# A change to a kernel

A Trainium2 kernel in raw Bass. Each change is traced through the code before it is run; then its result is given, and at the end why.

## The inputs

From the reference program:

~~~python
D_MODEL = 1024
BATCH = 1
SEQ = 256
DEPTH = 1
DEC_BATCH = 8
DEC_SEQ = 4
PAST_LEN = 256
PAGE_SIZE = 128
N_HEADS = 8
HEAD_DIM = D_MODEL // N_HEADS
N_KV_HEADS = 2
GROUP = N_HEADS // N_KV_HEADS
N_IDX_HEADS = 8
IDX_DIM = 64
TOPK_MAX = 256
Q_BLOCK = 128
D_CONV = D_MODEL
CONV_WIDTH = 31
N_SUBKEYS = 128
N_EXPERTS = N_SUBKEYS * N_SUBKEYS
PEER_HEADS = 8
PEER_KEY_DIM = 256
PEER_HALF = PEER_KEY_DIM // 2
PEER_TOPK = 16
PEER_CHUNK = 256
N_ADA = 6
EPS = 1e-6
NEG_INF = -1e30
SPLITS = (N_HEADS * HEAD_DIM, N_KV_HEADS * HEAD_DIM, N_KV_HEADS * HEAD_DIM,
          N_IDX_HEADS * IDX_DIM, IDX_DIM, N_IDX_HEADS, 2 * D_CONV, 2 * D_MODEL)
D_IN = sum(SPLITS)
F32 = jnp.float32
kernel_name = 'dsa_conformer_peer_adaln_decode_step'
~~~

The reference program's inputs, by name, type and shape:

~~~text
x_prompt: float32 [1, 256, 1024]
x_sample: float32 [8, 4, 1024]
cache_k: float32 [20, 128, 2, 128]
cache_v: float32 [20, 128, 2, 128]
cache_idx_k: float32 [20, 128, 64]
state_conv: float32 [8, 30, 1024]
page_table: int32 [8, 2]
c_prompt: float32 [1, 1024]
c_sample: float32 [8, 1024]
w_ada: float32 [1024, 6144]
b_ada: float32 [6144]
g_norm1: float32 [1024]
g_norm2: float32 [1024]
w_in: float32 [1024, 6216]
g_q: float32 [128]
g_k: float32 [128]
w_o_attn: float32 [1024, 1024]
w_dw: float32 [31, 1024]
b_dw: float32 [1024]
ln_g: float32 [1024]
ln_b: float32 [1024]
w_conv_out: float32 [1024, 1024]
w_out: float32 [1024, 1024]
w_q_peer: float32 [1024, 2048]
sub_keys1: float32 [128, 128]
sub_keys2: float32 [128, 128]
u_emb: float32 [16384, 1024]
v_emb: float32 [16384, 1024]
~~~

## The kernel

This version passes the check below. Parts that the changes do not touch are left out, as marked.

~~~python
from contextlib import ExitStack
import numpy as np
import concourse.bass as bass
from concourse import mybir
P = 128
D = 1024
KC = D // P
TP, NSEQ, TD = 256, 8, 4
TS = NSEQ * TD
T = TP + TS
NQ = TP // P
NT = NQ + 1
NG = 1 + NSEQ
H, KV = 8, 2
HG = H // KV
IH, ID = 8, 64
CW = 31
LEFT = CW - 1
PAGE, NPAGES = 128, 2
PAST = PAGE * NPAGES
PROMPT_TOPK = TP // 4
SAMPLE_TOPK = (PAST + TD) // 4
NSUB, PH, PTOP = 128, 8, 16
EPS = 1e-6
NEG = -1e30
TAKEN = -3e38
R = 4
ADA_COLS = 512
NGRP = 6 * D // ADA_COLS
NFIRST = 2 * D // ADA_COLS
CG = ADA_COLS // P
QK_SCALE = P ** -0.5
IDX_SCALE = ID ** -0.5
HEAD_SCALE = IH ** -0.5
VW = KV * P + IH
CONV = [(kind, k) for k in range(KC) for kind in ("conv_a", "conv_g")]
LINEAR = (CONV[:12] + [("ki", 0)] + [("qi", n) for n in range(4)] + CONV[12:]
# ... lines 38 to 42 left out
TILE, NLIN = {}, NFIRST * R
for key in LINEAR:
    TILE[key] = NLIN
    NLIN += R if key[0] == "ada" else 1
NTILES = NLIN + 2 * NSUB
MIXED = T // 4
BEFORE = 36
SOFTMAX = 20
TURN = BEFORE - R
AFTER = NSUB - MIXED - BEFORE
assert BEFORE % R == 0 and MIXED % R == 0 and AFTER % R == 0 and NSUB % R == 0
def slot_of(c):
    return (NLIN + c) % R
def loads_before(c):
    return (NLIN + c) // R
BANKED = []
for key in LINEAR:
# ... lines 60 to 64 left out
NBANK = 3
BANK = {key: n % NBANK for n, key in enumerate(BANKED)}
ACT_EVAC, n_evac = {}, 0
for key in BANKED:
    if key[0] in ("ki", "qi", "v", "gate_a", "gate_b", "ada", "peer_q"):
        n_evac += 1
        ACT_EVAC[key] = n_evac
    if key[0] in ("k", "q"):
        n_evac += 2
        ACT_EVAC[key] = n_evac
QK = [("k", n) for n in range(KV)] + [("q", n) for n in range(H)]
def tokens(t):
    return (slice(t * P, t * P + P), P) if t < NQ else (slice(TP, T), TS)
def build(nc, a):
    f32, f32r, bf16 = mybir.dt.float32, mybir.dt.float32r, mybir.dt.bfloat16
    i32, u32 = mybir.dt.int32, mybir.dt.uint32
    ALU, ACT, AX = mybir.AluOpType, mybir.ActivationFunctionType, mybir.AxisListType
    with ExitStack() as ctx:
        def sb(name, *shape, dt=f32):
            return ctx.enter_context(nc.sbuf_tensor(name, [P] + list(shape), dt))
        def sem(name):
            return ctx.enter_context(nc.semaphore(name))
# ... lines 87 to 89 left out
        ident = sb("ident", P)
        ones = sb("ones", P)
        iota = sb("iota", P, dt=bf16)
        gnorm = sb("gnorm", 2, KC)
        ring = sb("ring", R, D)
        split = sb("split", 2, 2, D, dt=f32r)
        h2r = sb("h2r", 2, KC * T, dt=f32r)
        pages = sb("pages", NSEQ * NPAGES, dt=i32)
        NBIG = NSUB * T
        big = sb("big", NBIG)
        gate_mat = big[:, :].rearrange("p (i t) -> p i t", t=T)
        class Region:
            def __init__(self, tensor, size):
                self.tensor, self.size, self.at = tensor, size, 0
            def take(self, *shape, dt=None):
                n = int(np.prod(shape))
                v = self.tensor[:, self.at:self.at + n]
                self.at += n
                assert self.at <= self.size, (self.at, self.size)
                if dt is not None:
                    v = v.bitcast(dt)
                names = "abcd"[:len(shape)]
                if len(shape) > 1:
                    v = v.rearrange(f"p ({' '.join(names)}) -> p {' '.join(names)}",
                                    **{c: s for c, s in zip(names[1:], shape[1:])})
                return v
        early = Region(big, NBIG)
        hT = early.take(KC, T)
# ... lines 118 to 149 left out
        rz.at = z_at
# ... lines 151 to 162 left out
        r1.at = KC * T
# ... lines 164 to 180 left out
        ri.at = i_at
# ... lines 182 to 186 left out
        h2 = late.take(KC, T)
# ... lines 188 to 207 left out
        NPARTS = 3
        NHOT = 4
        at = 5 * T // 2
        hot2 = sb("hot2", NHOT, P, dt=bf16)
        hot1 = late_x[:, at:at + NHOT * NPARTS * P // 2].bitcast(bf16)\
            .rearrange("p (s a i) -> p s a i", a=NPARTS, i=P)
        at += NHOT * NPARTS * P // 2
        act = late_x[:, at:at + 2 * T].rearrange("p (s t) -> p s t", t=T)
        assert at + 2 * T <= KC * T
        act_b = late_x[:, 0:R * T].rearrange("p (s t) -> p s t", t=T)
        wr = h2r[:, :, :].rearrange("p a n -> p (a n)")[:, 0:4 * T].rearrange("p (s a t) -> p s a t", a=2, t=T)
        end = Region(big, NBIG)
        xe = end.take(KC, T)
        ye = end.take(KC, T)
        dtmp = end.take(TS)
        act_dram = nc.dram_tensor("act_dram", [NSUB, P, T], f32, kind="Internal").ap()
        x_dram = nc.dram_tensor("x_dram", [P, KC, T], f32, kind="Internal").ap()
        ps = [ctx.enter_context(nc.psum_tensor(f"ps{b}", [P, 512], f32)) for b in range(8)]
        lin, stb, pa = ps[0:NBANK], ps[3], ps[4:8]
        tile_loaded = [sem(f"tile_loaded{s}") for s in range(R)]
        tile_done = sem("tile_done")
# ... lines 229 to 233 left out
        lo_ready = sem("lo_ready")
        hi_used = sem("hi_used")
        act_stored = [sem(f"act_stored{s}") for s in range(2)]
        act_loaded = [sem(f"act_loaded{s}") for s in range(R)]
        x_stored = sem("x_stored")
        x_loaded = sem("x_loaded")
        h2_hi = sem("h2_hi")
        h2_lo = sem("h2_lo")
        wq_hi = sem("wq_hi")
        wq_lo = sem("wq_lo")
        hot_used = sem("hot_used")
        w_hi = sem("w_hi")
        w_lo = sem("w_lo")
        parts_ready = sem("parts_ready")
        conv_stored = sem("conv_stored")
        mask_in = sem("mask_in")
# ... lines 250 to 266 left out
        h_ready = sem("h_ready")
# ... lines 268 to 281 left out
        conv_ready = sem("conv_ready")
# ... lines 283 to 314 left out
        h2_ready = sem("h2_ready")
# ... lines 316 to 330 left out
        def seq(v, n=TD):
            return v.rearrange("p (b t) -> p b t", t=n)
        block = ctx.enter_context(nc.Block())
        @block.sync
        def _(sp):
            def load(n, slot):
                sp.dma_start(ring[:, slot, :], a["stream"][n]).then_inc(tile_loaded[slot], 16)
            for n in range(R):
                load(n, n)
            with sp.Fori(0, (NLIN - R) // R) as g:
                for s in range(R):
                    sp.wait_ge(tile_done, g * R + (s + 1))
                    sp.dma_start(ring[:, s, :], a["stream"][bass.ds(g * R + (R + s), 1)].rearrange("o p n -> (o p) n"))\
                        .then_inc(tile_loaded[s], 16)
            for n in range(NLIN - NLIN % R, NLIN):
                sp.wait_ge(tile_done, n - R + 1)
                load(n, n % R)
            for c in range(R):
                sp.wait_ge(tile_done, NLIN + c - R + 1)
                load(NLIN + c, slot_of(c))
            def load_expert(c, n):
                sp.wait_ge(hi_ready, c + 1)
                sp.wait_ge(lo_ready, c + 1)
                sp.dma_start(ring[:, slot_of(n), :],
                             a["stream"][bass.ds(c + (NLIN + R), 1)].rearrange("o p n -> (o p) n"))\
                    .then_inc(tile_loaded[slot_of(n)], 16)
            def u_turn(g):
                for n in range(R):
                    load_expert(g * R + n, n)
                    sp.wait_ge(gelued, g * R + (n + 1))
                    sp.dma_start(act_dram[bass.ds(g * R + n, 1)].rearrange("o p t -> (o p) t"), act[:, n % 2])\
                        .then_inc(act_stored[n % 2], 16)
# ... lines 363 to 387 left out
        def _(pool):
            pool.dma_start(pages[0:1, :], a["pages"]).then_inc(pages_in, 16)
            nc.gpsimd.memset(zp[:, :, 0:LEFT], 0.0).then_inc(zeroed, 1)
            nc.gpsimd.memset(ones[:, :], 1.0).then_inc(zeroed, 1)
            nc.gpsimd.memset(eps, EPS).then_inc(zeroed, 1)
            pool.wait_ge(mod_turned, 1)
            pool.dma_start(v_w, a["v_w"]).then_inc(vw_in, 16)
            for dst, src in ((dist_w, "dist"), (causal_w, "causal")):
                pool.dma_start(dst, a[src]).then_inc(mask_in, 16)
            pool.wait_ge(pages_in, 16)
            for n in range(NSEQ * NPAGES):
                page = pool.value_load(pages[0:1, n:n + 1], min_val=0, max_val=a["cache_k"].shape[0] - 1)
                for dst, src in ((cache_i[0:ID, n], "cache_i"), (cache_i[ID:P, n], "cache_i"),
                                 (cache_k[:, n].rearrange("p v n -> p (v n)"), "cache_k"), (cache_v[:, n], "cache_v")):
                    pool.dma_start(dst, a[src][bass.ds(page, 1)].rearrange("o p n -> (o p) n")).then_inc(cache_in, 16)
            pool.wait_ge(conv_in, 64)
            taps = 0
            for pair in range(KC // 2):
                ks = slice(2 * pair, 2 * pair + 2)
                def wide(v):
                    return v.unsqueeze(2).unsqueeze(3).to_broadcast([P, 2, NSEQ, TD])
                pool.wait_ge(z_ready, 4 * pair + 4)
# ... lines 410 to 413 left out
                if pair:
                    pool.wait_ge(y_sample, pair)
                nc.gpsimd.tensor_tensor(ys, zs[:, ks, :, 0:TD], wide(wdw[:, ks, 0]), ALU.mult).then_inc(pool_step, 1)
                nc.gpsimd.tensor_tensor(tap[:, 1], zs[:, ks, :, 1:1 + TD], wide(wdw[:, ks, 1]), ALU.mult)\
                    .then_inc(pool_step, 1)
                taps += 2
                for j in range(1, CW):
# ... lines 421 to 424 left out
                    pool.wait_ge(pool_step, taps - (j < CW - 1))
                    nc.gpsimd.tensor_tensor(ys, ys, tap[:, j % 3], ALU.add).then_inc(pool_step, 1)
                    taps += 1
                pool.wait_ge(pool_step, taps)
                nc.gpsimd.tensor_tensor(ys, ys, wide(cvec[:, 0, ks]), ALU.add).then_inc(y_sample, 1)
            pool.wait_ge(y_prompt, KC)
            pool.wait_ge(y_sample, KC // 2)
            pool.wait_ge(conv_stored, 32)
            for dst, src in ((alibi_past, "alibi_past"), (alibi_new[0:TS], "alibi_new"), (own[0:TS], "own")):
                pool.dma_start(dst, a[src]).then_inc(attn_in, 16)
            pool.wait_ge(merged, 1)
            pool.wait_ge(stored, 16 * 4)
            for n in range(2):
                pool.dma_start(sk[:, n], a["sub_keys"][n]).then_inc(peer_in, 16)
            for n in range(2 * PH):
                at = TILE["peer_q", n]
                pool.wait_ge(wq_hi, n + 1)
                if n >= 2:
                    pool.wait_ge(tile_done, at - 1)
                nc.gpsimd.tensor_tensor(split[:, n % 2, 1], ring[:, at % R, :], split[:, n % 2, 0].bitcast(f32),
                                        ALU.subtract).then_inc(wq_lo, 1)
            pool.wait_ge(tile_done, NLIN)
            def cut_low(c, n, used, value=None):
                pool.wait_ge(hi_ready, c + 1)
                if value is not None:
                    pool.wait_ge(used, value)
                nc.gpsimd.tensor_tensor(split[:, n % 2, 1], ring[:, slot_of(n), :], split[:, n % 2, 0].bitcast(f32),
                                        ALU.subtract).then_inc(lo_ready, 1)
            for n in range(R):
                cut_low(n, n, u_done, n - 1 if n >= 2 else None)
# ... lines 455 to 463 left out
        def _(eng):
            def square_all(src, *ready):
                eng.wait_ge(*ready)
                nc.scalar.activation(xn[:, :, :], src[:, :, :], ACT.Square).then_inc(squares, 1)
            def root(value):
                eng.wait_ge(stats, value)
                nc.scalar.activation(rstd, stb[:, 0:T], ACT.Sqrt, bias=eps, scale=1.0 / D).then_inc(stat_r, 1)
            eng.dma_start(cT, a["cT"]).then_inc(inputs, 16)
            eng.dma_start(x[:, :, :], a["xT"]).then_inc(inputs, 16)
            for dst, src in ((ident[:, :], "ident"), (iota_f, "iota"), (gnorm[:, :, :], "gnorm"), (badaT, "badaT")):
                eng.dma_start(dst, a[src]).then_inc(consts, 16)
            for dst, src in ((zs[:, :, :, 0:LEFT], "stateT"), (wdw, "wdw"), (cvec, "cvec"), (qkg, "qkg")):
                eng.dma_start(dst, a[src]).then_inc(conv_in, 16)
            eng.wait_ge(inputs, 32)
            nc.scalar.activation(cs, cT, ACT.Sigmoid).then_inc(c_sig, 1)
# ... lines 479 to 481 left out
            with eng.Fori(0, NFIRST // 2) as g:
                for b in range(2):
                    eng.wait_ge(tile_done, g * (2 * R) + (b + 1) * R)
                    nc.scalar.activation(m_row[:, bass.ds(g * (2 * ADA_COLS) + b * ADA_COLS, ADA_COLS)],
                                         lin[b][0:NG, :], ACT.Copy).then_inc(ada_copied, 1)
            def evac(key, dst, func=ACT.Copy):
                eng.wait_ge(tile_done, TILE[key] + 1)
                nc.scalar.activation(dst, lin[BANK[key]][:, 0:T], func).then_inc(act_evac, 1)
            def qk_root_of(n):
                eng.wait_ge(qk_sums, n + 1)
                nc.scalar.activation(sq_qk[n], stb[:, 0:T], ACT.Sqrt, bias=eps, scale=1.0 / P).then_inc(qk_root, 1)
            for key in BANKED[:BANKED.index(("gate_a", 0))]:
                kind, m = key
                if kind == "conv_g":
                    eng.wait_ge(tile_done, TILE[key] + 1)
                    nc.scalar.activation(sig[:, m], lin[BANK[key]][:, 0:T], ACT.Sigmoid).then_inc(sig_ready, 1)
                elif kind == "ki":
                    evac(key, ki)
# ... lines 500 to 506 left out
                else:
                    n = QK.index(key)
                    evac(key, kT[:, m] if kind == "k" else q[:, m])
                    evac(key, sq_qk[n], ACT.Square)
                    if n:
                        qk_root_of(n - 1)
            qk_root_of(len(QK) - 1)
            for n in range(NQ * IH):
                if n == 6:
                    square_all(y, y_centred, 1)
                if n == 12:
                    root(3)
                if n % 2 == 0:
                    evac(("gate_a", n // 2), ga[:, n // 2], ACT.Sigmoid)
                keys = P * (n // IH + 1)
                eng.wait_ge(idx_prod, n + 1)
                if n >= 2:
                    eng.wait_ge(idx_used, n - 1)
                nc.scalar.activation(relu[:, n % 2, 0:keys], pa[n % 2][:, 0:keys], ACT.Relu, scale=IDX_SCALE)\
                    .then_inc(idx_relu, 1)
# ... lines 527 to 532 left out
                nc.scalar.activation(s_relu[:, :, cols], pa[par][:, 0:256].rearrange("p (m b) -> p m b", m=NPAGES),
                                     ACT.Relu, scale=IDX_SCALE).then_inc(s_relued, 1)
                nc.scalar.activation(n_relu[0:TS, cols], pa[par][0:TS, 256:384], ACT.Relu, scale=IDX_SCALE)\
                    .then_inc(s_relued, 1)
            eng.wait_ge(qk_ready, KV)
            for n in range(KC):
                evac(("gate_b", n), gb[:, n], ACT.Sigmoid)
                if n == 1:
                    eng.wait_ge(y_scaled, KC)
                    nc.scalar.activation(xn[:, :, :], y[:, :, :], ACT.Sigmoid).then_inc(y_sig, 1)
            for n in range(NQ * H + 2):
                if n < NQ * H:
                    keys = P * (n // H + 1)
                    eng.wait_ge(row_max, n + 1)
                    nc.scalar.activation(lg[:, n % 2, 0:keys], lg[:, n % 2, 0:keys], ACT.Exp, bias=stat[:, n, 0:1],
                                         accum_out=stat[:, n, 1:2]).then_inc(exped, 1)
                if 1 <= n <= NQ * H:
# ... lines 550 to 552 left out
                    if m >= 2:
                        eng.wait_ge(mixed, m - 1)
                    nc.scalar.activation(prT[:, m % 2, 0:keys], pa[2][:, 0:keys], ACT.Copy).then_inc(turned_copied, 1)
                if n >= 2:
                    m = n - 2
# ... lines 558 to 560 left out
                if n % 2 == 1 and n < NQ * H:
                    g = n // 2
                    key = ("ada", NFIRST + g)
                    eng.wait_ge(tile_done, TILE[key] + R)
                    if g >= 2:
                        eng.wait_ge(mod_turned, g)
                    nc.scalar.activation(m_row2[:, g % 2], lin[BANK[key]][0:NG, :], ACT.Copy).then_inc(act_evac, 1)
            for g in range(2):
                eng.wait_ge(s_rowmax, g + 1)
# ... lines 570 to 576 left out
            for k in range(KC):
                eng.wait_ge(x1_ready, 3 * k + 3)
                nc.scalar.activation(xn[:, k], x[:, k], ACT.Square).then_inc(squares2, 1)
            eng.wait_ge(x1_ready, 3 * KC)
            eng.dma_start(x_dram, x[:, :, :]).then_inc(x_stored, 16)
            root(4)
            def cut_query(n):
                at = TILE["peer_q", n]
                eng.wait_ge(tile_loaded[at % R], 16 * (at // R + 1))
                if n >= 2:
                    eng.wait_ge(tile_done, at - 1)
                nc.scalar.activation(split[:, n % 2, 0], ring[:, at % R, :], ACT.Copy).then_inc(wq_hi, 1)
            cut_query(0)
            for k in range(KC):
                eng.wait_ge(h2_ready, 3 * k + 3)
                nc.scalar.activation(h2r[:, 0, k * T:(k + 1) * T], h2[:, k], ACT.Copy).then_inc(h2_hi, 1)
            eng.wait_ge(stored, 16 * 4)
            for n in range(2 * PH):
                if n + 1 < 2 * PH:
                    cut_query(n + 1)
                evac(("peer_q", n), qh[:, n])
                if n % 4 == 3:
                    for t in range(NT):
                        m = n // 4 * NT + t
                        rows = tokens(t)[1]
                        eng.wait_ge(pscore, m + 1)
                        nc.scalar.activation(sc[0:rows, t, n - 3:n + 1],
                                             pa[m % 4][0:rows, :].rearrange("p (a b) -> p a b", b=NSUB), ACT.Copy)\
                            .then_inc(pscore_copied, 1)
            def cut_high(c, n, loaded, first=False):
                eng.wait_ge(tile_loaded[slot_of(n)], loaded)
                if not first:
                    eng.wait_ge(hi_used, c - 1)
                    eng.wait_ge(lo_ready, c - 1)
                nc.scalar.activation(split[:, n % 2, 0], ring[:, slot_of(n), :], ACT.Copy).then_inc(hi_ready, 1)
            def gelu(c, n, first=False):
                eng.wait_ge(u_done, c + 1)
                if not first:
                    eng.wait_ge(act_stored[n % 2], 16 * (c // 2))
                nc.scalar.activation(act[:, n % 2], ps[n % 2][:, 0:T], ACT.Gelu_apprx_tanh).then_inc(gelued, 1)
            def first_of(n):
                return 16 * (loads_before(n) + 1)
            eng.wait_ge(x_stored, 16)
            eng.wait_ge(tile_done, NLIN)
            cut_high(0, 0, first_of(0), True)
            for c in range(R):
                cut_high(c + 1, (c + 1) % R, first_of((c + 1) % R) + 16 * ((c + 1) // R), c == 0)
                gelu(c, c, c < 2)
            def turn(g, tokens4):
                for n in range(R):
                    m = (n + 1) % R
                    cut_high(g * R + (n + 1), m, g * 16 + (first_of(m) + 16 * ((n + 1) // R)))
                    eng.wait_ge(u_done, g * R + (n + 1))
                    eng.wait_ge(act_stored[n % 2], g * 32 + 16 * (n // 2))
                    nc.scalar.activation(act[:, n % 2], ps[n % 2][:, 0:T], ACT.Gelu_apprx_tanh).then_inc(gelued, 1)
                    if tokens4:
                        eng.wait_ge(hot_used, g * (2 * R) + 2 * (n + 1 - BEFORE))
                        nc.scalar.activation(gate_mat[:, :, bass.ds(g * (4 * R) + 4 * (n - BEFORE), 4)],
                                             ps[2 + n % 2][:, :].rearrange("p (t i) -> p i t", t=4), ACT.Copy)\
                            .then_inc(gate_copied, 1)
# ... lines 637 to 644 left out
            for n in range(3):
                eng.wait_ge(picks_turned, n + 1)
                nc.scalar.activation(parts[:, n], pa[n][:, 0:T], ACT.Copy).then_inc(picks_copied, 1)
            turn(TURN // R, False)
            eng.wait_ge(parts_ready, 5)
            with eng.Fori(BEFORE // R, (BEFORE + MIXED) // R) as g:
                turn(g, True)
            with eng.Fori((BEFORE + MIXED) // R, NSUB // R) as g:
                turn(g, False)
            def v_turn(g, first=False, last=False):
                for n in range(R):
                    eng.wait_ge(weighted, g * R + (n + 1))
                    if not first or n >= 2:
                        eng.wait_ge(o_done, g * R + (n - 1))
                    nc.scalar.activation(wr[:, n % 2, 0], act_b[:, n], ACT.Copy).then_inc(w_hi, 1)
                    m = (n + 1) % R
                    if not (last and n == R - 1):
                        cut_high(g * R + (NSUB + n + 1), m, g * 16 + (first_of(m) + 16 * (NSUB // R + (n + 1) // R)))
# ... lines 663 to 668 left out
        def _(dve):
            V = nc.vector
            steps = [0]
            def step(ins):
                steps[0] += 1
                ins.then_inc(dve_step, 1)
            def settle(back=0):
                dve.wait_ge(dve_step, steps[0] - back)
            def root(n):
                dve.wait_ge(stat_r, n)
                step(V.reciprocal(rstd, rstd))
                settle()
            def over_chunks(v):
                return v.unsqueeze(1).to_broadcast([P, KC, T])
            def wide(v):
                return v.unsqueeze(2).to_broadcast([P, NSEQ, TD])
            def modulate(src, dst, which, ready):
                for k in range(KC):
                    step(V.tensor_tensor(xn[:, k], src[:, k], rstd, ALU.mult))
                    smp = seq(dst[:, k, TP:T])
                    settle()
                    V.tensor_tensor(smp, seq(xn[:, k, TP:T]), wide(scl[:, which, k, 1:NG]), ALU.mult)\
                        .then_inc(ready, 1)
                    V.tensor_scalar(dst[:, k, 0:TP], xn[:, k, 0:TP], scl[:, which, k, 0:1],
                                    mod[:, 3 * which, k, 0:1], ALU.mult, ALU.add).then_inc(ready, 1)
                    dve.wait_ge(ready, 3 * k + 1)
                    V.tensor_tensor(smp, smp, wide(mod[:, 3 * which, k, 1:NG]), ALU.add).then_inc(ready, 1)
            dve.wait_ge(c_sig, 1)
            V.tensor_tensor(cs, cs, cT, ALU.mult).then_inc(c_silu, 1)
# ... lines 698 to 700 left out
            dve.wait_ge(mod_turned, 1)
            def modulation(turned_rows, lo, hi, w):
                n = (hi - lo) * KC
                step(V.tensor_tensor(mod[:, lo:hi].rearrange("p a k g -> p (a k) g"),
                                     turned_rows[:, 0:n * NG].rearrange("p (a g) -> p a g", g=NG),
                                     badaT[:, lo * KC:hi * KC].unsqueeze(2).to_broadcast([P, n, NG]), ALU.add))
                settle()
                step(V.tensor_scalar(scl[:, w], mod[:, 3 * w + 1], 1.0, None, ALU.add))
                settle()
                step(V.tensor_tensor(scl[:, w], scl[:, w], gnorm[:, w].unsqueeze(2).to_broadcast([P, KC, NG]),
                                     ALU.mult))
                settle()
# ... lines 713 to 716 left out
            for pair in range(KC // 2):
                for k in (2 * pair, 2 * pair + 1):
                    dve.wait_ge(tile_done, TILE["conv_a", k] + 1)
                    dve.wait_ge(sig_ready, k + 1)
                    V.tensor_tensor(zp[:, k, LEFT:], pa[k % 4][:, 0:TP], sig[:, k, 0:TP], ALU.mult)\
# ... lines 722 to 797 left out
            for taken in range(0, SAMPLE_TOPK, 8):
# ... lines 799 to 809 left out
                if taken == 8:
                    dve.wait_ge(y_sig, 1)
                    V.tensor_tensor(y[:, :, :], y[:, :, :], xn[:, :, :], ALU.mult).then_inc(conv_ready, 1)
            settle()
            for t in range(NQ):
# ... lines 815 to 829 left out
            for n in range(KC):
                key = ("conv_out", n)
                dve.wait_ge(tile_done, TILE[key] + 1)
                dve.wait_ge(act_evac, ACT_EVAC["gate_b", n])
                V.tensor_tensor(gb[:, n], lin[BANK[key]][:, 0:T], gb[:, n], ALU.mult).then_inc(gated, 1)
            for n in range(NQ * H + 1):
                if n < NQ * H:
# ... lines 837 to 869 left out
            for g in range(2):
                dve.wait_ge(s_rows, g + 1)
                step(V.tensor_copy(s_row[:, g], pa[2 + g][:, 0:PAST + TS]))
                settle()
                V.tensor_reduce(s_stat[:, g, 0:1], s_row[:, g], AX.X, ALU.max, negate=True).then_inc(s_rowmax, 1)
            for g in range(2):
                dve.wait_ge(s_exped, g + 1)
# ... lines 877 to 886 left out
            for n in range(KC):
                key = ("attn_out", n)
                dve.wait_ge(tile_done, TILE[key] + 1)
                V.tensor_tensor(ga[:, n], lin[BANK[key]][:, 0:T], ga[:, n], ALU.mult).then_inc(gated, 1)
            dve.wait_ge(gated, 2 * KC)
            V.tensor_tensor(ga[:, :, :], ga[:, :, :], gb[:, :, :], ALU.add).then_inc(merged, 1)
            dve.wait_ge(mod_turned, 1 + NGRP - NFIRST)
            modulation(stb, 2, 6, 1)
            def residual(k, src, which, xin, dst, tmp, done):
                V.scalar_tensor_tensor(dst[:, k, 0:TP], src[0], mod[:, which, k, 0:1], xin[:, k, 0:TP],
                                       ALU.mult, ALU.add).then_inc(done, 1)
                V.tensor_tensor(seq(tmp), seq(src[1]), mod[:, which, k, 1:NG].unsqueeze(2).to_broadcast([P, NSEQ, TD]),
                                ALU.mult).then_inc(done, 1)
                dve.wait_ge(done, 3 * k + 2)
                V.tensor_tensor(dst[:, k, TP:T], tmp, xin[:, k, TP:T], ALU.add).then_inc(done, 1)
                dve.wait_ge(done, 3 * k + 3)
            for n in range(KC):
                key = ("out", n)
                dve.wait_ge(tile_done, TILE[key] + 1)
                bank = lin[BANK[key]]
                residual(n, (bank[:, 0:TP], bank[:, TP:T]), 2, x, x, dtmp_early, x1_ready)
            root(3)
            modulate(x, h2, 1, h2_ready)
            for k in range(KC):
                part = slice(k * T, (k + 1) * T)
                dve.wait_ge(h2_hi, k + 1)
                V.tensor_tensor(h2r[:, 1, part], h2[:, k], h2r[:, 0, part].bitcast(f32), ALU.subtract)\
                    .then_inc(h2_lo, 1)
            for grp in range(4):
                dve.wait_ge(pscore_copied, (grp + 1) * NT)
                units = [(t, n) for t in range(NT) for n in range(4 * grp, 4 * grp + 4)]
                nu = len(units)
                def each(fn):
                    for t, n in units:
                        rows = tokens(t)[1]
                        settle(nu - 1)
                        step(fn(rows, t, n))
# ... lines 924 to 951 left out
            for t in range(NT):
                r = tokens(t)[1]
                V.tensor_tensor(tv[0:r, t], tv[0:r, t], gsum[0:r, t, :, 0].unsqueeze(2)
                                .to_broadcast([r, PH, PTOP]), ALU.subtract).then_inc(top_max, 1)
            for t in range(NT):
                r = tokens(t)[1]
# ... lines 958 to 1006 left out
            def one_hot(token, slot):
                col = bass.ds(token, 1)
                V.tensor_scalar(hot2[:, slot], iota[:, :], picked[:, 1, col], None, ALU.is_equal)
                for n in range(NPARTS):
                    last = V.tensor_scalar(hot1[:, slot, n], iota[:, :], picked[:, 0, col], picked[:, 2 + n, col],
                                           ALU.is_equal, ALU.mult)
                return last
            def token_pairs(g, first=False):
                for pair in range(2):
                    if not first:
                        dve.wait_ge(hot_used, g * 2 + (pair - 1))
                    for j in range(2):
                        last = one_hot(g * 4 + (2 * pair + j), 2 * pair + j)
                    last.then_inc(hot_ready, 1)
# ... lines 1021 to 1024 left out
            def weights(g, behind):
                for n in range(R):
                    dve.wait_ge(act_loaded[n], g * 16 + 16)
                    V.tensor_tensor(act_b[:, n], act_b[:, n],
                                    gate_mat[:, bass.ds(g * R + n, 1)].rearrange("p o t -> p (o t)"), ALU.mult)\
                        .then_inc(weighted, 1)
                    if n or behind:
                        low(g * R + (n - 1), (n - 1) % R)
            def low(c, n):
                dve.wait_ge(w_hi, c + 1)
                V.tensor_tensor(wr[:, n % 2, 1], act_b[:, n], wr[:, n % 2, 0].bitcast(f32), ALU.subtract)\
                    .then_inc(w_lo, 1)
# ... lines 1037 to 1045 left out
        def _(pe):
            MM = nc.tensor.matmul
            def sums(src, out, n):
                for k in range(n):
                    last = MM(out[:, 0:T], ones[:, :], src[:, k], start=(k == 0), stop=(k == n - 1))
                return last
            def linear(key, rhs, chunk_ready=None):
                if key[0] == "conv_a":
                    bank = pa[key[1] % 4]
                    if key[1] >= 4:
                        pe.wait_ge(z_ready, 2 * (key[1] - 4) + 2)
                else:
                    bank = lin[BANK[key]]
                    free(BANKED.index(key))
                pe.wait_ge(tile_loaded[TILE[key] % R], 16 * (TILE[key] // R + 1))
                w = ring[:, TILE[key] % R, :].rearrange("p (k m) -> p k m", m=P)
                for k in range(KC):
                    if chunk_ready is not None:
                        pe.wait_ge(chunk_ready, 3 * k + 3)
                    last = MM(bank[:, 0:T], w[:, k], rhs[:, k], start=(k == 0), stop=(k == KC - 1))
                last.then_inc(tile_done, 1)
            def free(n):
                if n < NBANK:
                    return
                kind, m = key = BANKED[n - NBANK]
                if kind == "conv_g":
                    pe.wait_ge(sig_ready, m + 1)
                elif kind in ("conv_out", "attn_out"):
                    pe.wait_ge(gated, m + 1 + (KC if kind == "attn_out" else 0))
                elif kind == "out":
                    pe.wait_ge(x1_ready, 3 * m + 2)
                else:
                    pe.wait_ge(act_evac, ACT_EVAC[key])
            pe.wait_ge(zeroed, 3)
            pe.wait_ge(squares, 1)
            sums(xn, stb, KC).then_inc(stats, 1)
            pe.wait_ge(c_silu, 1)
            def ada_columns(g):
                for b in range(2):
                    for s in range(R):
                        pe.wait_ge(tile_loaded[s], g * 32 + 16 * (b + 1))
                        w = ring[:, s, :].rearrange("p (k m) -> p k m", m=ADA_COLS)
                        for j in range(2):
                            k = 2 * s + j
                            last = MM(lin[b][0:NG, :], cs[:, k], w[:, j], start=(k == 0), stop=(k == KC - 1))
                        last.then_inc(tile_done, 1)
            ada_columns(0)
            with pe.Fori(1, NFIRST // 2) as g:
# ... lines 1094 to 1102 left out
            def qk_sum(n):
                pe.wait_ge(act_evac, ACT_EVAC[QK[n]])
                if n:
                    pe.wait_ge(qk_root, n)
                MM(stb[:, 0:T], ones[:, :], sq_qk[n], start=True, stop=True).then_inc(qk_sums, 1)
            for key in LINEAR[:LINEAR.index(("gate_a", 0))]:
                if key == ("k", 0):
# ... lines 1110 to 1117 left out
                linear(key, hT, h_ready if key == ("conv_a", 0) else None)
                if key in QK[1:]:
                    qk_sum(QK.index(key) - 1)
            pe.wait_ge(z_ready, 2 * KC)
            for n in range(NQ * IH):
                if n % 2 == 0:
                    linear(("gate_a", n // 2), hT)
                if n == 0:
                    qk_sum(len(QK) - 1)
                if n == 2:
                    pe.wait_ge(y_prompt, KC)
                    pe.wait_ge(y_sample, KC // 2)
                    pe.wait_ge(qk_root, len(QK))
# ... lines 1131 to 1153 left out
                          ki[half, TP:T], qi[half, :, TP:T], start=True, stop=True)
            last.then_inc(s_idx_prod, 1)
            pe.wait_ge(s_wi, 2)
            MM(pa[2][:, 0:IH * TS], ones[0:TS, :], wi_diag[0:TS].rearrange("p a b -> p (a b)"), start=True, stop=True)\
                .then_inc(s_wi_prod, 1)
            for n in range(KC):
                linear(("gate_b", n), hT)
                if n == 1:
                    pe.wait_ge(s_summed, 2)
                    for m in range(NPAGES):
                        nc.tensor.transpose(pa[3][0:TS, m * P:(m + 1) * P], s_iscT[:, m], ident[:, :])
                    nc.tensor.transpose(pa[3][0:TS, PAST:PAST + TS], s_iscT[0:TS, NPAGES], ident[0:TS, 0:TS])\
                        .then_inc(s_turned, 1)
# ... lines 1167 to 1177 left out
                last = MM(out, kT[:, kv, TP:T],
                          q[:, kv * HG:(kv + 1) * HG, TP:T].rearrange("p h (b t) -> p h b t", t=TD),
                          start=True, stop=True)
            last.then_inc(s_logits, 1)
            pe.wait_ge(conv_ready, 1)
            for n in range(KC):
                linear(("conv_out", n), y)
            def ada_half(g, part):
                key = ("ada", NFIRST + g)
                if part == 0:
                    free(BANKED.index(key))
                for s in (2 * part, 2 * part + 1):
                    n = TILE[key] + s
                    pe.wait_ge(tile_loaded[n % R], 16 * (n // R + 1))
                    w = ring[:, n % R, :].rearrange("p (k m) -> p k m", m=ADA_COLS)
                    for j in range(2):
                        k = 2 * s + j
                        last = MM(lin[BANK[key]][0:NG, :], cs[:, k], w[:, j], start=(k == 0), stop=(k == KC - 1))
                    last.then_inc(tile_done, 1)
            def ada_turn(g):
                pe.wait_ge(act_evac, ACT_EVAC["ada", NFIRST + g])
                for j in range(CG):
                    at = (g * CG + j) * NG
                    last = nc.tensor.transpose(stb[:, at:at + NG], m_row2[:, g % 2, j * P:(j + 1) * P],
                                               ident[0:NG, 0:NG])
                last.then_inc(mod_turned, 1)
# ... lines 1204 to 1269 left out
                if n < KC:
                    linear(("out", n), ga)
                if n:
                    pe.wait_ge(squares2, n)
                    last = MM(stb[:, 0:T], ones[:, :], xn[:, n - 1], start=(n == 1), stop=(n == KC))
            last.then_inc(stats, 1)
            h_hi, h_lo = (h2r[:, part].rearrange("p (k t) -> p k t", t=T) for part in range(2))
            def query(n):
                key = ("peer_q", n)
                free(BANKED.index(key))
                out = lin[BANK[key]][:, 0:T]
                hi, lo = (split[:, n % 2, part].rearrange("p (k m) -> p k m", m=P) for part in range(2))
                pe.wait_ge(wq_hi, n + 1)
                for k in range(KC):
                    if n == 0:
                        pe.wait_ge(h2_hi, k + 1)
                    MM(out, hi[:, k], h_hi[:, k], start=(k == 0), stop=False)
                pe.wait_ge(wq_lo, n + 1)
                for k in range(KC):
                    MM(out, lo[:, k], h_hi[:, k], start=False, stop=False)
                for k in range(KC):
                    if n == 0:
                        pe.wait_ge(h2_lo, k + 1)
                    last = MM(out, hi[:, k], h_lo[:, k], start=False, stop=(k == KC - 1))
                last.then_inc(tile_done, 1)
            pe.wait_ge(peer_in, 32)
            for n in range(2 * PH):
                query(n)
                if n % 4 == 3:
                    pe.wait_ge(act_evac, ACT_EVAC["peer_q", n])
                    for t in range(NT):
                        m = n // 4 * NT + t
                        cols, rows = tokens(t)
                        if m >= 4:
# ... lines 1304 to 1308 left out
            pe.wait_ge(pscore_copied, 4 * NT)
            def scores(c, n, first=False, gates=None):
                pe.wait_ge(hi_ready, c + 1)
                if not first:
# ... lines 1313 to 1338 left out
            for n in range(R):
                scores(TURN + n, n)
            def gate_tokens(q, n, pair, first=False):
                if pair == 0 and not first:
                    pe.wait_ge(gate_copied, q - 1)
                pe.wait_ge(hot_ready, q * 2 + (pair + 1))
                for s in (2 * pair, 2 * pair + 1):
                    for part in range(NPARTS):
                        last = MM(ps[2 + n % 2][:, s * P:(s + 1) * P], hot2[:, s], hot1[:, s, part],
                                  start=(part == 0), stop=(part == NPARTS - 1))
                last.then_inc(hot_used, 1)
# ... lines 1350 to 1354 left out
            with pe.Fori((BEFORE + MIXED) // R, NSUB // R) as g:
                for n in range(R):
                    scores(g * R + n, n)
            def outputs(c, n, first=False, last=False):
                v = [split[:, n % 2, part].rearrange("p (k m) -> p k m", m=P) for part in range(2)]
                def product(v_part, w_part, start=False, stop=False):
                    for k in range(KC):
                        ins = MM(ps[k][:, 0:T], v[v_part][:, k], wr[:, n % 2, w_part], start=start, stop=stop)
                        if stop:
                            ins.then_inc(bank_done, 1)
                    return ins
# ... lines 1366 to 1390 left out
    key = np.arange(NPAGES)[None, :] * P + p[:, None]
# ... lines 1392 to 1406 left out
    def chunks(m):
        return m.reshape(-1, m.shape[-1] // P, P).transpose(2, 1, 0)
    def cut(w):
        return w.reshape(KC, P, -1, P).transpose(2, 1, 0, 3).reshape(-1, P, D)
# ... lines 1411 to 1421 left out
    for key, n in TILE.items():
# ... lines 1423 to 1445 left out
OUTS = {"yT": (P, KC, T), "kT": (P, KV, T), "v_prompt": (P, NQ, KV * P), "v_sample": (TS, KV * P), "kiT": (ID, T),
        "convpT": (P, KC, LEFT), "convsT": (P, KC, NSEQ, LEFT)}
def kernel(**inputs):
# ... lines 1449 to 1453 left out
    for name, m in arrays.items():
        aps[name] = nc.dram_tensor(f"in_{name}", m.shape, mybir.dt.from_np(m.dtype), kind="ExternalInput").ap()
    for name, shape in OUTS.items():
        aps[name] = nc.dram_tensor(f"out_{name}", shape, mybir.dt.float32, kind="ExternalOutput").ap()
# ... lines 1458 to 1469 left out
~~~

## The check

Each version is built for the chip and then run in the instruction-level simulator with its race detector on. The run must end, and the outputs must be finite and agree with the reference within bounds. A version can fail by a data race, a semaphore race, a deadlock, NaN or inf, wrong values, a read of memory that it has not written, or a refusal by the build. The simulator fills memory that was never written with NaN and refuses most reads of bytes that still belong to an earlier tile. The race detector takes semaphore waits and drains, with what follows from them, as order. Queue order serves between TensorE's matmuls and transposes, except in the row-tile case below; on another engine it does not order a compute instruction's write after an earlier compute instruction's read, whatever the distance. It also counts as data races, when nothing orders them, two engines on one PSUM bank and 32-partition quadrant, reads included; two matmuls from different row tiles of one tiling mode into one bank and quadrant; and two Pool instructions in which different Q7 cores both read or both write the same 16 partitions, the cores being counted from each operand's start partition. A wait on an engine's compute instruction covers its earlier compute instructions. Most reads of SBUF or PSUM bytes last written under another tensor's name are refused, padding included.

## Change 1, to the kernel above

~~~diff
--- before.py
+++ after.py
@@ -72,6 +72,8 @@
     if key[0] in ("k", "q"):
         n_evac += 2
         ACT_EVAC[key] = n_evac
+STAGES = [("gate_a", "gate_b"), ("conv_out",), ("peer_q",)]
+CUT = [key for key in LINEAR if any(key[0] in kinds for kinds in STAGES)]
 QK = [("k", n) for n in range(KV)] + [("q", n) for n in range(H)]
 def tokens(t):
     return (slice(t * P, t * P + P), P) if t < NQ else (slice(TP, T), TS)
@@ -93,7 +95,7 @@
         gnorm = sb("gnorm", 2, KC)
         ring = sb("ring", R, D)
         split = sb("split", 2, 2, D, dt=f32r)
-        h2r = sb("h2r", 2, KC * T, dt=f32r)
+        rhs_parts = sb("h2r", 2, KC * T, dt=f32r)
         pages = sb("pages", NSEQ * NPAGES, dt=i32)
         NBIG = NSUB * T
         big = sb("big", NBIG)
@@ -215,7 +217,7 @@
         act = late_x[:, at:at + 2 * T].rearrange("p (s t) -> p s t", t=T)
         assert at + 2 * T <= KC * T
         act_b = late_x[:, 0:R * T].rearrange("p (s t) -> p s t", t=T)
-        wr = h2r[:, :, :].rearrange("p a n -> p (a n)")[:, 0:4 * T].rearrange("p (s a t) -> p s a t", a=2, t=T)
+        wr = rhs_parts[:, :, :].rearrange("p a n -> p (a n)")[:, 0:4 * T].rearrange("p (s a t) -> p s a t", a=2, t=T)
         end = Region(big, NBIG)
         xe = end.take(KC, T)
         ye = end.take(KC, T)
@@ -237,10 +239,10 @@
         act_loaded = [sem(f"act_loaded{s}") for s in range(R)]
         x_stored = sem("x_stored")
         x_loaded = sem("x_loaded")
-        h2_hi = sem("h2_hi")
-        h2_lo = sem("h2_lo")
-        wq_hi = sem("wq_hi")
-        wq_lo = sem("wq_lo")
+        rhs_hi = sem("rhs_hi")
+        rhs_lo = sem("rhs_lo")
+        lin_hi = sem("lin_hi")
+        lin_lo = sem("lin_lo")
         hot_used = sem("hot_used")
         w_hi = sem("w_hi")
         w_lo = sem("w_lo")
@@ -400,6 +402,9 @@
                 for dst, src in ((cache_i[0:ID, n], "cache_i"), (cache_i[ID:P, n], "cache_i"),
                                  (cache_k[:, n].rearrange("p v n -> p (v n)"), "cache_k"), (cache_v[:, n], "cache_v")):
                     pool.dma_start(dst, a[src][bass.ds(page, 1)].rearrange("o p n -> (o p) n")).then_inc(cache_in, 16)
+            pool.wait_ge(rhs_hi, KC)
+            nc.gpsimd.tensor_tensor(rhs_parts[:, 1], hT[:, :, :].rearrange("p k t -> p (k t)"), rhs_parts[:, 0].bitcast(f32),
+                                    ALU.subtract).then_inc(rhs_lo, KC)
             pool.wait_ge(conv_in, 64)
             taps = 0
             for pair in range(KC // 2):
@@ -432,17 +437,25 @@
             pool.wait_ge(conv_stored, 32)
             for dst, src in ((alibi_past, "alibi_past"), (alibi_new[0:TS], "alibi_new"), (own[0:TS], "own")):
                 pool.dma_start(dst, a[src]).then_inc(attn_in, 16)
+            def low_tiles(kinds):
+                for n, key in enumerate(CUT):
+                    if key[0] in kinds:
+                        pool.wait_ge(lin_hi, n + 1)
+                        if n >= 2:
+                            pool.wait_ge(tile_done, TILE[CUT[n - 2]] + 1)
+                        nc.gpsimd.tensor_tensor(split[:, n % 2, 1], ring[:, TILE[key] % R, :],
+                                                split[:, n % 2, 0].bitcast(f32), ALU.subtract).then_inc(lin_lo, 1)
+            low_tiles(STAGES[0])
+            for k in range(KC):
+                pool.wait_ge(rhs_hi, KC + k + 1)
+                nc.gpsimd.tensor_tensor(rhs_parts[:, 1, k * T:(k + 1) * T], y[:, k],
+                                        rhs_parts[:, 0, k * T:(k + 1) * T].bitcast(f32), ALU.subtract).then_inc(rhs_lo, 1)
+            low_tiles(STAGES[1])
             pool.wait_ge(merged, 1)
             pool.wait_ge(stored, 16 * 4)
             for n in range(2):
                 pool.dma_start(sk[:, n], a["sub_keys"][n]).then_inc(peer_in, 16)
-            for n in range(2 * PH):
-                at = TILE["peer_q", n]
-                pool.wait_ge(wq_hi, n + 1)
-                if n >= 2:
-                    pool.wait_ge(tile_done, at - 1)
-                nc.gpsimd.tensor_tensor(split[:, n % 2, 1], ring[:, at % R, :], split[:, n % 2, 0].bitcast(f32),
-                                        ALU.subtract).then_inc(wq_lo, 1)
+            low_tiles(STAGES[2])
             pool.wait_ge(tile_done, NLIN)
             def cut_low(c, n, used, value=None):
                 pool.wait_ge(hi_ready, c + 1)
@@ -487,6 +500,18 @@
             def evac(key, dst, func=ACT.Copy):
                 eng.wait_ge(tile_done, TILE[key] + 1)
                 nc.scalar.activation(dst, lin[BANK[key]][:, 0:T], func).then_inc(act_evac, 1)
+            def cut_tile(key):
+                n, at = CUT.index(key), TILE[key]
+                eng.wait_ge(tile_loaded[at % R], 16 * (at // R + 1))
+                if n >= 2:
+                    eng.wait_ge(tile_done, TILE[CUT[n - 2]] + 1)
+                nc.scalar.activation(split[:, n % 2, 0], ring[:, at % R, :], ACT.Copy).then_inc(lin_hi, 1)
+            def cut_rhs(src, ready, each):
+                for k in range(KC):
+                    if k == 0 or each:
+                        eng.wait_ge(ready, max(1, each * (k + 1)))
+                    nc.scalar.activation(rhs_parts[:, 0, k * T:(k + 1) * T], src[:, k], ACT.Copy).then_inc(rhs_hi, 1)
+            cut_rhs(hT, h_ready, 3)
             def qk_root_of(n):
                 eng.wait_ge(qk_sums, n + 1)
                 nc.scalar.activation(sq_qk[n], stb[:, 0:T], ACT.Sqrt, bias=eps, scale=1.0 / P).then_inc(qk_root, 1)
@@ -511,12 +536,14 @@
                     if n:
                         qk_root_of(n - 1)
             qk_root_of(len(QK) - 1)
+            cut_tile(("gate_a", 0))
             for n in range(NQ * IH):
                 if n == 6:
                     square_all(y, y_centred, 1)
                 if n == 12:
                     root(3)
                 if n % 2 == 0:
+                    cut_tile(CUT[n // 2 + 1])
                     evac(("gate_a", n // 2), ga[:, n // 2], ACT.Sigmoid)
                 keys = P * (n // IH + 1)
                 eng.wait_ge(idx_prod, n + 1)
@@ -536,10 +563,15 @@
                     .then_inc(s_relued, 1)
             eng.wait_ge(qk_ready, KV)
             for n in range(KC):
+                cut_tile(CUT[KC + n + 1])
                 evac(("gate_b", n), gb[:, n], ACT.Sigmoid)
                 if n == 1:
                     eng.wait_ge(y_scaled, KC)
                     nc.scalar.activation(xn[:, :, :], y[:, :, :], ACT.Sigmoid).then_inc(y_sig, 1)
+            eng.wait_ge(tile_done, TILE["gate_b", KC - 1] + 1)
+            cut_rhs(y, conv_ready, 0)
+            for n in range(1, KC):
+                cut_tile(("conv_out", n))
             for n in range(NQ * H + 2):
                 if n < NQ * H:
                     keys = P * (n // H + 1)
@@ -580,20 +612,13 @@
             eng.wait_ge(x1_ready, 3 * KC)
             eng.dma_start(x_dram, x[:, :, :]).then_inc(x_stored, 16)
             root(4)
-            def cut_query(n):
-                at = TILE["peer_q", n]
-                eng.wait_ge(tile_loaded[at % R], 16 * (at // R + 1))
-                if n >= 2:
-                    eng.wait_ge(tile_done, at - 1)
-                nc.scalar.activation(split[:, n % 2, 0], ring[:, at % R, :], ACT.Copy).then_inc(wq_hi, 1)
-            cut_query(0)
-            for k in range(KC):
-                eng.wait_ge(h2_ready, 3 * k + 3)
-                nc.scalar.activation(h2r[:, 0, k * T:(k + 1) * T], h2[:, k], ACT.Copy).then_inc(h2_hi, 1)
+            cut_tile(("peer_q", 0))
+            eng.wait_ge(tile_done, TILE["conv_out", KC - 1] + 1)
+            cut_rhs(h2, h2_ready, 3)
             eng.wait_ge(stored, 16 * 4)
             for n in range(2 * PH):
                 if n + 1 < 2 * PH:
-                    cut_query(n + 1)
+                    cut_tile(("peer_q", n + 1))
                 evac(("peer_q", n), qh[:, n])
                 if n % 4 == 3:
                     for t in range(NT):
@@ -909,9 +934,9 @@
             modulate(x, h2, 1, h2_ready)
             for k in range(KC):
                 part = slice(k * T, (k + 1) * T)
-                dve.wait_ge(h2_hi, k + 1)
-                V.tensor_tensor(h2r[:, 1, part], h2[:, k], h2r[:, 0, part].bitcast(f32), ALU.subtract)\
-                    .then_inc(h2_lo, 1)
+                dve.wait_ge(rhs_hi, 2 * KC + k + 1)
+                V.tensor_tensor(rhs_parts[:, 1, part], h2[:, k], rhs_parts[:, 0, part].bitcast(f32), ALU.subtract)\
+                    .then_inc(rhs_lo, 1)
             for grp in range(4):
                 dve.wait_ge(pscore_copied, (grp + 1) * NT)
                 units = [(t, n) for t in range(NT) for n in range(4 * grp, 4 * grp + 4)]
@@ -1076,6 +1101,27 @@
                     pe.wait_ge(x1_ready, 3 * m + 2)
                 else:
                     pe.wait_ge(act_evac, ACT_EVAC[key])
+            h_hi, h_lo = (rhs_parts[:, part].rearrange("p (k t) -> p k t", t=T) for part in range(2))
+            def linear_cut(key):
+                n = CUT.index(key)
+                stage, = (i for i, kinds in enumerate(STAGES) if key[0] in kinds)
+                first = n == 0 or CUT[n - 1][0] not in STAGES[stage]
+                free(BANKED.index(key))
+                out = lin[BANK[key]][:, 0:T]
+                hi, lo = (split[:, n % 2, part].rearrange("p (k m) -> p k m", m=P) for part in range(2))
+                pe.wait_ge(lin_hi, n + 1)
+                for k in range(KC):
+                    if first:
+                        pe.wait_ge(rhs_hi, stage * KC + k + 1)
+                    MM(out, hi[:, k], h_hi[:, k], start=(k == 0), stop=False)
+                pe.wait_ge(lin_lo, n + 1)
+                for k in range(KC):
+                    MM(out, lo[:, k], h_hi[:, k], start=False, stop=False)
+                for k in range(KC):
+                    if first:
+                        pe.wait_ge(rhs_lo, stage * KC + k + 1)
+                    last = MM(out, hi[:, k], h_lo[:, k], start=False, stop=(k == KC - 1))
+                last.then_inc(tile_done, 1)
             pe.wait_ge(zeroed, 3)
             pe.wait_ge(squares, 1)
             sums(xn, stb, KC).then_inc(stats, 1)
@@ -1121,7 +1167,7 @@
             pe.wait_ge(z_ready, 2 * KC)
             for n in range(NQ * IH):
                 if n % 2 == 0:
-                    linear(("gate_a", n // 2), hT)
+                    linear_cut(("gate_a", n // 2))
                 if n == 0:
                     qk_sum(len(QK) - 1)
                 if n == 2:
@@ -1157,7 +1203,7 @@
             MM(pa[2][:, 0:IH * TS], ones[0:TS, :], wi_diag[0:TS].rearrange("p a b -> p (a b)"), start=True, stop=True)\
                 .then_inc(s_wi_prod, 1)
             for n in range(KC):
-                linear(("gate_b", n), hT)
+                linear_cut(("gate_b", n))
                 if n == 1:
                     pe.wait_ge(s_summed, 2)
                     for m in range(NPAGES):
@@ -1181,7 +1227,7 @@
             last.then_inc(s_logits, 1)
             pe.wait_ge(conv_ready, 1)
             for n in range(KC):
-                linear(("conv_out", n), y)
+                linear_cut(("conv_out", n))
             def ada_half(g, part):
                 key = ("ada", NFIRST + g)
                 if part == 0:
@@ -1273,28 +1319,9 @@
                     pe.wait_ge(squares2, n)
                     last = MM(stb[:, 0:T], ones[:, :], xn[:, n - 1], start=(n == 1), stop=(n == KC))
             last.then_inc(stats, 1)
-            h_hi, h_lo = (h2r[:, part].rearrange("p (k t) -> p k t", t=T) for part in range(2))
-            def query(n):
-                key = ("peer_q", n)
-                free(BANKED.index(key))
-                out = lin[BANK[key]][:, 0:T]
-                hi, lo = (split[:, n % 2, part].rearrange("p (k m) -> p k m", m=P) for part in range(2))
-                pe.wait_ge(wq_hi, n + 1)
-                for k in range(KC):
-                    if n == 0:
-                        pe.wait_ge(h2_hi, k + 1)
-                    MM(out, hi[:, k], h_hi[:, k], start=(k == 0), stop=False)
-                pe.wait_ge(wq_lo, n + 1)
-                for k in range(KC):
-                    MM(out, lo[:, k], h_hi[:, k], start=False, stop=False)
-                for k in range(KC):
-                    if n == 0:
-                        pe.wait_ge(h2_lo, k + 1)
-                    last = MM(out, hi[:, k], h_lo[:, k], start=False, stop=(k == KC - 1))
-                last.then_inc(tile_done, 1)
             pe.wait_ge(peer_in, 32)
             for n in range(2 * PH):
-                query(n)
+                linear_cut(("peer_q", n))
                 if n % 4 == 3:
                     pe.wait_ge(act_evac, ACT_EVAC["peer_q", n])
                     for t in range(NT):
~~~

### Trace

1. The hunks in order.
 - Constants: `STAGES` and `CUT` list the gate_a, gate_b, conv_out and peer_q tiles.
 - Names: `h2r` becomes `rhs_parts` (same SBUF tensor), `h2_hi/h2_lo` become `rhs_hi/rhs_lo`, and `wq_hi/wq_lo` become `lin_hi/lin_lo`. `wr` follows the rename.
 - Pool: one subtract over all of `hT` with `then_inc(rhs_lo, KC)`, `low_tiles` for three stages, and eight subtracts of `y`.
 - ScalarE: `cut_tile` and `cut_rhs` (`hT`, `y`, `h2`) among the evacuations.
 - VectorE: the `h2` low part now waits `rhs_hi` at `2 * KC + k + 1`.
 - TensorE: `linear_cut` replaces `linear` for gates and conv_out, and replaces `query`.

2. Indices. By the use of `CUT[n // 2 + 1]`, gate_a is 0..7, gate_b 8..15, conv_out 16..23, peer_q 24..39. The order inside `LINEAR` lies partly in left-out lines, but the PE loops run gate_a, gate_b, conv_out and peer_q in that order, and the streamed tiles must match it. ScalarE cuts tile 0 before the loop, then n=0 cuts 1, n=14 cuts 8 (gate_b 0). The gate_b loop cuts 9..16, so n=7 cuts conv_out 0. Then `range(1, KC)` gives 17..23, and peer_q follows from 24. Each tile is cut once, in order, so `lin_hi` n+1 means tile n.

3. `split` reuse. Does tile n overwrite slot n%2 too soon? `cut_tile` waits `tile_done, TILE[CUT[n - 2]] + 1`. PE issued that increment after `pe.wait_ge(lin_lo, n + 1)` for tile n-2, so Pool's read of the high half and PE's reads are both over. For n=24 the wait is on CUT[22], conv_out 6. Pool's low write has the same wait plus `lin_hi, n + 1`. For peer_q n≥2 the old value `at - 1` equals `TILE[n-2] + 1`, since those tiles are consecutive. Closed across all three stages.

4. `ring` reuse. PE no longer waits `tile_loaded` for these tiles, but ScalarE does, with `16 * (at // R + 1)`, and PE waits `lin_hi`. Pool reads the ring after `lin_hi`, hence after the load. SP reloads a slot only after the tile's `tile_done`, which follows `lin_hi` and `lin_lo`. No later load can therefore come before either reader.

5. `rhs_parts`, stage 0. ScalarE writes the high part after `h_ready` 3, 6, ..., 24, the same counts that PE used for conv_a. Pool waits `rhs_hi` 8, so `hT` and the high part are complete, and writes all of the low part with +8. PE on gate_a 0 waits `rhs_hi` 1..8 and `rhs_lo` 1..8. Later gate tiles skip those waits, but they follow on PE.

6. Stage 1. Does ScalarE overwrite the high part while gate_b reads it? The line before is `eng.wait_ge(tile_done, TILE["gate_b", KC - 1] + 1)`. Pool's stage-0 subtract also read that half, and PE had waited on its `rhs_lo`. `cut_rhs(y, conv_ready, 0)` waits value 1 once, which covers all of `y`. Pool then waits `rhs_hi` 9..16 and raises `rhs_lo` to 9..16, and PE waits `1 * KC + k + 1`. Anything that later reuses `hT` or `y` behind PE's tiles is ordered after the new Pool and ScalarE reads too, because PE waited on both.

7. Stage 2. ScalarE waits conv_out 7, then cuts `h2` to `rhs_hi` 17..24. VectorE waits 17..24 and raises `rhs_lo` to 17..24. Two engines now increment `rhs_lo`. Can a wait be met by the wrong one? VectorE's first increment follows `rhs_hi` 17, which follows conv_out 7 on PE, whose first tile waited `rhs_lo` 16. All Pool increments therefore come before all VectorE ones: no semaphore race. `wr` reuses the tensor under the same name after the queries, as before.

8. The increment of 8. The Trainium skill's overview says compute semaphores increment by 1, while DMA increments by 16. Does `then_inc(rhs_lo, KC)` on a Pool instruction break that? The method takes a count and DMAs give 16, but no other printed compute instruction gives more than 1. Whether the build refuses 8 is not shown. As a count it is consistent: waits 1..8 are all met by one completed instruction. This stays a small open risk.

9. Operand legality. Pool takes SBUF only: `hT`, `y`, `ring`, `split`, `rhs_parts`, never PSUM. All start at partition 0, so each Q7 core stays on its own 16 partitions. Shapes: `hT` flattened is 8*288 = 2304 elements per partition, equal to `rhs_parts[:, 0]`. The matmuls pair two f32r operands at N=288, under 512, as `query` did. Only the first has `start`, and the chain of 24 stays in one bank. The second and third groups of eight accumulate where the bits are set.

10. Deadlock at gate_a 0. PE needs `lin_lo` 1 there, and Pool issues it only after `y_prompt` 8, `y_sample` 4 and `conv_stored` 32. Formerly PE asked for `y_prompt` only at n=2, after `qk_sum(len(QK) - 1)`. Does any of these depend on PE past gate_a 0? `y_sample` is Pool's own, from `z_ready` and `conv_in`. PE waited `z_ready` 2*KC before the loop, and `z_ready` needs only conv tiles and sigmoids. `y_prompt` is made in left-out VectorE lines; if those waited for the last `qk_root` first, a cycle would form. The printed lines do not show such a wait, and `y_prompt` needs only the z data by its meaning.

11. `conv_stored`. SP's program up to NLIN contains no such DMA, so it is issued from left-out Pool or ScalarE lines. If ScalarE issued it after the index loop there would be a cycle. Pool's left-out lines behind the `z_ready` wait are another place for it. Nothing printed decides this, so it remains a risk and not a finding.

12. Deadlock on ScalarE early. `cut_rhs(hT, h_ready, 3)` stands before the conv_g sigmoids. VectorE's `modulate` into `hT` uses `rstd`, `scl` and its own steps. Those need earlier ScalarE work (`root`, the ada copies), which is ahead in the queue. ScalarE therefore proceeds, and the sigmoids follow.

13. Deadlock in the loops. At n=0 ScalarE cuts tile 1 before evacuating gate_a 0. Its load needs only the tile four earlier to be done, and the split slot is fresh. At n=2 the cut of tile 2 waits for gate_a 0, evacuated already. Around conv_out, ScalarE stays in cuts 17..23 before any softmax. Cut 7 needs conv_out 5 done, and PE's bank for it needs `gated` from conv_out 2. VectorE reaches that after `conv_ready` and the prompt selection, needing `act_evac` for gate_b, all issued earlier. Lines 815 to 829 are left out, but VectorE begins softmax row maxima only after the conv_out loop, so waiting for softmax exponentials there would have no source. Pool reaches stage 1 before `merged`, so it does not wait on attention.

14. Does the `y_sig` chain survive? `conv_ready` needs `y_sig`, issued at gate_b n=1, before `cut_rhs(y, ...)`. Before it stand cut 10 and evacuation of gate_b 1, neither dependent on `conv_ready`. The order is consistent.

15. Values. High times high, low times high, and high times low gives near-fp32 products, the same recipe the queries used. Nothing reads a stale half: stages 5 to 7 order every rewrite.

16. Weighing. No race or semaphore fault is seen. The riskiest new access is the `rhs_parts` high rewrite for `y`, closed by `eng.wait_ge(tile_done, TILE["gate_b", KC - 1] + 1)`. The residual dangers are a cycle through left-out producers of `y_prompt` and `conv_stored`, then the increment of 8. The forecast is a pass.

Verdict before the run: it passes the check (chance of passing: 73 in 100).

### Result

The version deadlocked.

~~~text
DeadlockException: Deadlock detected!
simulate(): machine quiescent with 16 timeline(s) still parked — deadlock:
  core 0 I-1116: parked on SemWait { wait: SyncWait { sync_type: semaphore, id: 122, ant_name: Some("lin_hi"), wait_mode: sem_ge_imm, wait_value: Some(1), wait_reg: None }, receive_overhead_ns: 35 }
  core 0 I-1499: parked on SemWait { wait: SyncWait { sync_type: semaphore, id: 151, ant_name: Some("qk_sums"), wait_mode: sem_ge_imm, wait_value: Some(10), wait_reg: None }, receive_overhead_ns: 8 }
  core 0 I-3016: parked on SemWait { wait: SyncWait { sync_type: semaphore, id: 152, ant_name: Some("qk_root"), wait_mode: sem_ge_imm, wait_value: Some(10), wait_reg: None }, receive_overhead_ns: 7 }
[cut]
~~~

## Trying a fix

The message parks one engine on `lin_hi` 1, ScalarE on `qk_sums` 10 and another, likely VectorE, on `qk_root` 10; the remaining timelines are cut. `QK` has 10 entries. ScalarE runs `qk_root_of(len(QK) - 1)`, which waits for `qk_sums` 10, before `cut_tile(("gate_a", 0))`, the source of `lin_hi` 1. TensorE has issued sums 0 to 8 and issues the tenth only after `linear_cut(("gate_a", 0))`, which itself waits for `lin_hi` 1. The old `linear` waited only for load and bank, so replacing it closed the cycle. A repair can put the tenth sum before the first cut product. Moving only ScalarE's cut leaves that sum behind `lin_lo` 1 and all of Pool's waits; moving the sum on TensorE frees `qk_root` 10 too. The other printed cuts show no such inversion.

~~~diff
--- before.py
+++ after.py
@@ -1167,8 +1167,8 @@
             pe.wait_ge(z_ready, 2 * KC)
             for n in range(NQ * IH):
+                if n == 0:
+                    qk_sum(len(QK) - 1)
                 if n % 2 == 0:
                     linear_cut(("gate_a", n // 2))
-                if n == 0:
-                    qk_sum(len(QK) - 1)
                 if n == 2:
                     pe.wait_ge(y_prompt, KC)
~~~

The moved sum waits only for the squares of the last query and `qk_root` 9, both issued by ScalarE before its `qk_sums` 10 wait. ScalarE then reaches the cut of gate_a 0. The moved matmul keeps its waits on `stb`, so it brings no new race, and no count changes. The remaining risk is a second cycle or overlap in left-out lines, around the index products or the `y` parts, that this deadlock hid. Chance of passing: 82 in 100.

The patched version passed the check.

The run confirms that issuing the tenth sum before gate_a 0 ends the deadlock, and that it hid no fault the check can see; the patched version was not run on a chip. The patch cures the fault and keeps the whole change. It gives up the old place of gate_a 0 ahead of that sum, where its products could run before the last squares were ready. Setting ScalarE's `cut_tile(("gate_a", 0))` before `qk_root_of(len(QK) - 1)` would let `lin_hi` reach 1, but the tenth sum would still stand behind `lin_lo` 1 and so behind Pool's waits, `y_prompt` 8 among them. Whether that order is free of a cycle rests on left-out lines.

## Why change 1 failed

The rule that decides the case: two in-order engines deadlock when each has, ahead of the increment that the other waits for, a wait on an increment that the other issues later. It comes from the code and the message.

Before the change, gate_a 0 needed no work of ScalarE that stood behind `qk_root_of(len(QK) - 1)`, so TensorE could issue that product first and the last `qk_sum` after it.

A chip would hang too: the hang page of the Trainium skill names unsatisfiable semaphore waits as a cause (not run).

The trace in hindsight. Step 13 went wrong, with step 10. Step 13 starts "Deadlock in the loops" at n=0 and never looks at the neighbour of the added line, `qk_root_of(len(QK) - 1)` directly before `cut_tile(("gate_a", 0))`. Step 10 even quoted `qk_sum(len(QK) - 1)`, as standing before the old `y_prompt` wait, but asked only whether what Pool waits for depends on TensorE past gate_a 0 or on the last `qk_root`; the new `lin_hi` wait in gate_a 0 was not followed back to ScalarE. The printed lines sufficed.

The dangers that step 16 kept in front, unseen producers of `y_prompt` and `conv_stored` and the increment of 8, were not what failed. The patched version keeps those lines and passes.

Step 9 checks f32r pairing soundly. Step 15's "stages 5 to 7" means steps 5 to 7.

To carry over. When an instruction starts to wait for another engine's preparation, list every wait that stands ahead of the added preparation in that engine's queue, and check that none of them needs, directly or through a third engine, work that is issued behind the waiting instruction.
